# A change to a kernel

A Trainium2 kernel in Tile. Each change is traced through the code before it is run; then its result is given, and at the end why.

## The inputs

From the reference program:

~~~python
D_MODEL = 1024
BATCH = 1
SEQ = 4096
DEPTH = 1
DEC_BATCH = 8
DEC_SEQ = 4
PAST_LEN = 16384
PAGE_SIZE = 128
N_GROUPS = 4
GROUP_W = D_MODEL // N_GROUPS
MIX_W = N_GROUPS * GROUP_W
N_IN_BLOCKS = 12
IN_W = N_IN_BLOCKS * GROUP_W
SSM_CH = 16
SSM_GROUPS = GROUP_W // SSM_CH
SSM_STATE = 64
CONV_K = 3
HEAD_DIM = 64
SB_HEADS = GROUP_W // HEAD_DIM
SB_BIAS_INIT = -6.0
MEM_HEADS = 4
MEM_HEAD_DIM = GROUP_W // MEM_HEADS
N_MEM = 256
Q_BLOCK = 128
EPS = 1e-6
DT_MIN = 1e-3
DT_MAX = 1e-1
kernel_name = "hymba_s5_conv_stickbreak_mem_step"
~~~

The reference program's inputs, by name, type and shape:

~~~text
x_prompt: float32 [1, 4096, 1024]
x_sample: float32 [8, 4, 1024]
cache_sb_k: float32 [1280, 1, 128, 4, 64]
cache_sb_v: float32 [1280, 1, 128, 4, 64]
state_ssm_re: float32 [8, 1, 16, 64]
state_ssm_im: float32 [8, 1, 16, 64]
state_conv: float32 [8, 1, 2, 256]
cache_mem_k: float32 [8, 1, 256, 4, 64]
cache_mem_v: float32 [8, 1, 256, 4, 64]
page_table: int32 [8, 128]
mem_prompt: float32 [1, 256, 1024]
norm_g: float32 [1, 1024]
w_in: float32 [1, 1024, 3072]
w_out: float32 [1, 1024, 1024]
group_norm_g: float32 [1, 4, 256]
ssm_lambda_re: float32 [1, 16, 64]
ssm_lambda_im: float32 [1, 16, 64]
ssm_b_re: float32 [1, 16, 64, 16]
ssm_b_im: float32 [1, 16, 64, 16]
ssm_c_re: float32 [1, 16, 16, 64]
ssm_c_im: float32 [1, 16, 16, 64]
ssm_log_dt: float32 [1, 16]
ssm_d: float32 [1, 256]
ssm_w_glu: float32 [1, 256, 256]
conv_w: float32 [1, 3, 256]
sb_bias: float32 [1, 4]
w_mem_kv: float32 [1, 1024, 512]
final_norm_g: float32 [1024]
~~~

## The kernel

This version passes the check below. Parts that the changes do not touch are left out, as marked.

~~~python
import math
from contextlib import ExitStack
import concourse.bass as bass
import concourse.tile as tile
from concourse import mybir
from concourse._compat import with_exitstack
# ... lines 7 to 12 stand in the diff
PSUM = bass.MemoryType.PSUM
DRAM = bass.MemoryType.DRAM
SEQ, DM, GW = 4096, 1024, 256
KT = DM // 128
CH = 512
NCH = SEQ // CH
EPS = 1e-6
A_U, A_G, B_B, B_C, B_X, B_G, C_Q, C_K, C_V, C_G, M_Q, M_G = range(12)
def dap(ap, off, dims):
    return bass.AP(tensor=ap.tensor, offset=ap.offset + off, ap=dims)
@with_exitstack
def hymba_kernel(ctx: ExitStack, tc: tile.TileContext, x_p, x_s, cache_k, cache_v, s_re, s_im, s_conv,
# ... lines 25 to 31 left out
    mm, tr = nc.tensor.matmul, nc.tensor.transpose
    V, S, P, SP = nc.vector, nc.scalar, nc.gpsimd, nc.sync
    def act(out, in_, f=AF.Copy, **kw):
        return S.activation(out, in_, f, **kw)
    def tt(eng, out, a, b, op):
        return eng.tensor_tensor(out=out, in0=a, in1=b, op=op)
    cst = ctx.enter_context(tc.tile_pool(name="cst", bufs=1))
    dram = ctx.enter_context(tc.tile_pool(name="dram", bufs=1, space=DRAM))
    qscr = dram.tile([2, GW, SEQ], F32, name="qscr")
    kscr = dram.tile([2, GW, SEQ], F32, name="kscr")
    vscr = dram.tile([8, 2, 128, 4, 128], F32, name="vscr")
    gscr = dram.tile([GW, SEQ], F32, name="gscr")
    ascr = dram.tile([GW, SEQ], F32, name="ascr")
    mscr = [dram.tile([4, 128, 8, 128], F32, name=f"mscr{i}") for i in range(8)]
    hscr = dram.tile([32, 12 * GW], F32, name="hscr")
    yscr = dram.tile([8, 4, GW], F32, name="yscr")
    cscr = dram.tile([8, 6, GW], F32, name="cscr")
    PW = 5 * 128 + 2 * 129
    pack_d = dram.tile([128, 16, PW], F32, name="pack_d")
    ident = cst.tile([128, 128], F32, name="ident")
# ... lines 52 to 58 left out
    b4 = cst.tile([128, 4], F32, name="b4")
    nb4 = cst.tile([128, 4], F32, name="nb4")
# ... lines 61 to 64 left out
    def small_loads():
        SP.dma_start(b4, dap(sb_bias, 0, [[0, 128], [1, 4]]))
# ... lines 67 to 69 left out
    def biases():
        V.tensor_scalar(nb4, b4, -1.0, None, op0=ALU.mult)
        for h in range(4):
            V.tensor_copy(bdc[32 * h:32 * h + 32, 0:1], b4[32 * h:32 * h + 32, h:h + 1])
        V.tensor_scalar(bdc[:, 1:2], bdc[:, 0:1], -1.0, None, op0=ALU.mult)
    ycs = cst.tile([32, GW], F32, name="ycs")
    carry = cst.tile([128, 16], F32, name="carry")
    V.memset(carry, 0.0)
    bg = []
    def finish(g):
        for _ in g:
            pass
        if g in bg:
            bg.remove(g)
    def run_bg(skip=None):
        for g in list(bg):
            if g is not skip and next(g, "end") == "end":
                bg.remove(g)
    p1 = ExitStack()
    sb = p1.enter_context(tc.tile_pool(name="sb1", bufs=1))
    sx = ctx.enter_context(tc.tile_pool(name="sx", bufs=1, side="right"))
    ps = p1.enter_context(tc.tile_pool(name="ps1", bufs=1, space=PSUM))
    def ev(dt=F32, name="ev"):
        return sb.tile([128, 512], dt, tag="ev", name=name, bufs=5)
    def m4(name, shape=(128, 2, 512)):
        return sb.tile(list(shape), F32, tag="m4", name=name, bufs=5)
    def m8(name, shape=(128, 2, 1024)):
        return sb.tile(list(shape), F32, tag="m8", name=name, bufs=1)
    def trp(name="trp"):
        return ps.tile([128, 4, 128], F32, tag="tr", name=name, bufs=2)
    def msp(name="msp"):
        return ps.tile([128, 512], F32, tag="ms", name=name, bufs=2)
    ngr = sb.tile([128, DM], F32, name="ngr")
    wgl = cst.tile([128, 2, GW], F32, name="wgl")
    def consts():
        jp = ev(I32)[:, 0:128]
        P.iota(jp, pattern=[[1, 128]], base=0, channel_multiplier=-1)
        V.tensor_scalar(ident, jp, 0.0, None, op0=ALU.is_equal)
        t1 = ev()[:, 0:128]
        V.tensor_scalar(jmat, jp, 64.0, None, op0=ALU.is_equal)
# ... lines 110 to 115 left out
        tt(V, sel, ident[:, 0:33:32], ident[:, 64:97:32], ALU.add)
    def masks():
        pi = ev(I32)[:, 0:2]
        P.iota(pi[:, 0:1], pattern=[[0, 1]], base=0, channel_multiplier=1)
        pf = ev()[:, 0:5]
        pi, pj = pi[:, 0:1], pi[:, 1:2]
        V.tensor_scalar(pj, pi, 15, 2, op0=ALU.bitwise_and, op1=ALU.logical_shift_right)
        V.tensor_copy(pf[:, 0:1], pj)
        V.tensor_scalar(pj, pi, 5, None, op0=ALU.logical_shift_right)
        V.tensor_copy(pf[:, 1:2], pj)
        V.tensor_scalar(pj, pi, 3, None, op0=ALU.bitwise_and)
        V.tensor_copy(pf[:, 2:3], pj)
        V.tensor_scalar(pj, pi, 16, None, op0=ALU.bitwise_and)
# ... lines 129 to 136 left out
    def x_stats(x, n=128, then=lambda f: f()):
        ss = sb.tile([128, 4], F32, tag="ss", name="ss", bufs=4)
        for k in range(2):
            act(ev()[0:n], x[0:n, k * 512:(k + 1) * 512], AF.Square, accum_out=ss[0:n, k:k + 1])
        tt(V, ss[0:n, 0:1], ss[0:n, 0:1], ss[0:n, 1:2], ALU.add)
        V.tensor_scalar(ss[0:n, 0:1], ss[0:n, 0:1], 1.0 / DM, EPS, op0=ALU.mult, op1=ALU.add)
        tt(P, ss[0:n, 2:3], ss[0:n, 0:1], nhalf[0:n, 0:1], ALU.pow)
        then(lambda: V.scalar_tensor_tensor(x[0:n], x[0:n], ss[0:n, 2:3], ngr[0:n], op0=ALU.mult, op1=ALU.mult))
    xq = {}
    def x_tile(name="xt", dt=F32):
        return sx.tile([128, DM], dt, tag="xt", name=name, bufs=4)
# ... lines 148 to 150 left out
    def x_split(i, k4):
# ... lines 152 to 154 left out
        for k in range(4):
            tr(t[:, k, :], xs[:, (k4 * 4 + k) * 128:(k4 * 4 + k + 1) * 128], ident)
        hi = xh[:, k4 * 4:k4 * 4 + 4, 0, t0:t0 + 128]
        act(hi, t)
        tt(V, xh[:, k4 * 4:k4 * 4 + 4, 1, t0:t0 + 128], t, hi.bitcast(F32), ALU.subtract)
    def w_load(col):
        stg = sb.tile([128, KT, 128], F32, tag="stg", name="stg", bufs=2)
        SP.dma_start(stg, w_in[col // 128])
        return stg
    def w_split(stg, eng):
        whl = sb.tile([128, 2, KT, 128], F32R, tag="whl", name="whl", bufs=2)
        act(whl[:, 0], stg)
        lows.append(lambda: tt(eng, whl[:, 1], stg, whl[:, 0].bitcast(F32), ALU.subtract))
        return whl[:, 0], whl[:, 1]
    def proj(w, xh, o, t0, t1, between):
        hi, lo = w
        n = 4 if t1 - t0 > 256 else 2
        b = 4 - n
        for k in range(KT):
            mm(o[:, t0:t1], hi[:, k, :], xh[:, k, 0, t0:t1], start=(k == 0), stop=False)
            mm(o[:, t0:t1], hi[:, k, :], xh[:, k, 1, t0:t1], start=False, stop=False)
            mm(o[:, t0:t1], lo[:, k, :], xh[:, k, 0, t0:t1], start=False, stop=(k == KT - 1))
            if (k + 1) % (KT // n) == 0 and k + 1 < KT:
# ... lines 178 to 181 left out
    xsT = smpt[:, 0:256].rearrange("p (k n) -> p k n", k=KT)
    def sample_load():
        xt = x_tile()
        SP.dma_start(xt[0:32, :], x_s.rearrange("s t d -> (s t) d"))
        return xt
    def sample_x(xt):
        ti = ev(I32)[:, 0:128]
        P.iota(ti, pattern=[[0, 4], [1, 32]], base=128, channel_multiplier=-1)
        V.tensor_scalar(ti, ti, 31, None, op0=ALU.bitwise_and)
        V.tensor_scalar(rsum, ti, 0.0, None, op0=ALU.is_equal)
        x_stats(xt, 32)
    def sample_turn(xt):
        t = trp("xT")
        for k in range(KT):
            tr(t[:, k // 4, k % 4 * 32:k % 4 * 32 + 32], xt[0:32, k * 128:(k + 1) * 128], ident[0:32, 0:32])
        V.tensor_copy(smpt[:, 0:256], t[:, 0:2, :].rearrange("p a b -> p (a b)"))
    def sample_proj(stg, blk, ft):
        o = msp("sp")
        for k in range(KT):
# ... lines 201 to 204 left out
        soon.append(lambda: soon.append(lambda: soon.append(lambda: sample_sum(part, blk, ft))))
    def sample_sum(part, blk, ft):
        o = msp("ss")
        mm(o[:, 0:128], rsum, part, start=True, stop=True)
        if C_Q <= blk <= C_V:
            hq_done.append(blk)
            dst = hq[:, blk - C_Q, ft * 128:(ft + 1) * 128]
        else:
            dst = sb.tile([128, 128], F32, tag=f"r{ft + 1}", name="dst", bufs=1)
        act(dst, o[:, 0:128])
        if blk == C_Q:
            soon.append(lambda: dec_ready(ft))
        soon.append(lambda: SP.dma_start(hscr[:, blk * GW + ft * 128: blk * GW + ft * 128 + 128], dst[0:32]))
    def silu(o, then):
        sg = ev()
        act(sg, o, AF.Sigmoid)
# ... lines 221 to 224 left out
        soon.append(rest)
# ... lines 226 to 230 left out
    def merge_gen(Y, b, c, sqs):
        so = msp("so")
# ... lines 233 to 255 left out
    def split_store(o, dst, ft, tok):
        hi = ev(F32R)
        act(hi, o)
        soon.append(lambda: split_rest(o, hi, dst, ft, tok))
    def split_rest(o, hi, dst, ft, tok):
        lo = ev(F32R)
# ... lines 262 to 264 left out
    def natural_gen(f, ft, tok, dsts):
# ... lines 266 to 271 left out
        for d in dsts:
            dst = vscr[tok // 512, ft] if d is None else \
# ... lines 274 to 279 left out
        return sb.tile(list(shape), F32, name=name)
# ... lines 281 to 297 left out
        V.tensor_scalar(out, out, 1.0, None, op0=ALU.add)
        ki = kis_
        V.tensor_scalar(k, k, 127.0, None, op0=ALU.add)
        V.tensor_copy(ki, k)
        V.tensor_scalar(ki, ki, 23, None, op0=ALU.logical_shift_left)
# ... lines 303 to 316 left out
    def ssm_setup():
# ... lines 318 to 320 left out
        def T(name, n=1):
            used[0] += n
            return pad[:, used[0] - n:used[0], :].rearrange("p a b -> p (a b)")
# ... lines 324 to 358 left out
        sn, sh, cs = T("sn"), T("sh"), T("cs")
        act(sn, r, AF.Sin)
        act(sh, r, AF.Sin, scale=0.5)
# ... lines 362 to 383 left out
        V.tensor_scalar(fhi, f8, 16384.0, None, op0=ALU.mult)
# ... lines 385 to 390 left out
        bri, bir, b1, b2, bu, x1, x2 = (big[:, q, :].rearrange("p (g c) -> p g c", g=16) for q in range(7))
        for dst, top, bot in ((bri, b_re, b_im), (bir, b_im, b_re)):
# ... lines 393 to 480 left out
        return sb.tile([128, PW], F32, tag="pkt", name=name, bufs=3)
    def rotations():
        it = ev()[:, 0:129]
        P.iota(it, pattern=[[1, 129]], base=0, channel_multiplier=0, allow_small_or_imprecise_dtypes=True)
# ... lines 485 to 505 left out
    def ssm_gen(ufs, sc):
# ... lines 507 to 523 left out
        for ft in range(2):
# ... lines 525 to 537 left out
            for k in range(9):
                if pend is not None:
                    pk_, ub_, pp, kk = pend
# ... lines 541 to 561 left out
                xt = trp("xx")
# ... lines 563 to 565 left out
                cs, sn = pkt[:, 640:769], pkt[:, 769:898]
# ... lines 567 to 591 left out
        hp = msp("hp")
# ... lines 593 to 663 left out
        for hp in range(2):
            for i in range(2):
                tr(t[:, 2 * hp + i, :], mk[:, 0, i, hp * 128:(hp + 1) * 128], ident)
        for hp in range(2):
# ... lines 668 to 670 left out
    def mem_gen(mq, Y, hp):
        pts, mxs = [], []
        def scale(t):
# ... lines 674 to 684 left out
        def score(t):
# ... lines 686 to 688 left out
            mx = sb.tile([128, 8], F32, tag="mx", name="mx", bufs=4)
# ... lines 690 to 692 left out
            for h in range(2):
                act(p[:, h, :], s2[:, h * 256:(h + 1) * 256], AF.Exp, scale=0.125, bias=mx[:, 2 + h:3 + h],
                    accum_out=mx[:, 4 + h:5 + h])
# ... lines 696 to 748 left out
    U_G = 2
    NU = 32 // U_G
# ... lines 751 to 760 left out
        P.iota(io, pattern=[[0, 1]], base=0, channel_multiplier=1)
        V.tensor_scalar(io, io, 31, None, op0=ALU.bitwise_and)
# ... lines 763 to 772 left out
        P.indirect_dma_start(out=kq[j], out_offset=None, in_=ck_rows,
                             in_offset=bass.IndirectOffsetOnAxis(ap=idxk[:, u // NU, gg:gg + 1], axis=0))
# ... lines 775 to 799 left out
        P.iota(ti, pattern=[[0, 32], [1, 4]], base=128, channel_multiplier=-1)
        V.tensor_scalar(ti, ti, 3, None, op0=ALU.bitwise_and)
        V.tensor_scalar(lq, ti, 0.0, None, op0=ALU.is_equal)
        for o_ in oms:
# ... lines 804 to 807 left out
        P.iota(ti, pattern=[[0, 4], [1, 32]], base=0, channel_multiplier=-1)
        perm_o = ev()[0:16, 0:128]
        V.tensor_scalar(perm_o, ti, 0.0, None, op0=ALU.is_equal)
        P.iota(ti, pattern=[[4, 4], [100, 2], [0, 4], [1, 4]], base=0, channel_multiplier=-1)
        V.tensor_scalar(pt2, ti, 0.0, None, op0=ALU.is_equal)
# ... lines 813 to 820 left out
    def dec_q(ft):
        qt = sb.tile([128, 128], F32, tag="qT", name="qt", bufs=1)
# ... lines 823 to 826 left out
    def dec_new():
        big = m4("new", (128, 1024))[0:32]
        used = [0]
        def T(name, w):
            used[0] += w
            return big[:, used[0] - w:used[0]]
        qT, kT = T("qT", 256), T("kT", 256)
# ... lines 834 to 842 left out
        bt, om, tx, mk, wt = T("bt", 128), T("om", 128), T("tx", 132), T("mk", 32), qT[:, 0:128]
# ... lines 844 to 849 left out
        P.affine_select(out=mk, in_=mk, pattern=[[-1, 32]], compare_op=ALU.is_gt, fill=0.0, base=0,
                        channel_multiplier=1)
        m3 = mk.rearrange("p (s t) -> p s t", s=8)
        P.affine_select(out=m3, in_=m3, pattern=[[4, 8], [0, 4]], compare_op=ALU.is_gt, fill=0.0, base=4,
                        channel_multiplier=-1)
# ... lines 855 to 877 left out
        P.affine_select(out=sm, in_=sm, pattern=[[-4, 8]], compare_op=ALU.is_ge, fill=0.0, base=0,
                        channel_multiplier=1)
        P.affine_select(out=sm, in_=sm, pattern=[[4, 8]], compare_op=ALU.is_gt, fill=0.0, base=4,
                        channel_multiplier=-1)
# ... lines 882 to 891 left out
    def dec_end(s, to, tend):
        ob = osb
# ... lines 894 to 898 left out
        V.tensor_scalar(t4, hmask, tend, None, op0=ALU.mult)
# ... lines 900 to 913 left out
    def decode():
        nu = 8 * NU
        n = U_G * nu
        W = U_G * 128
# ... lines 918 to 924 left out
                kts[j] = sb.tile([128, 1024], F32, tag="kT", name="kT", bufs=2)
# ... lines 926 to 934 left out
        to = wt = wT = None
        Ts = {}
        for j in range(n + 6):
# ... lines 938 to 940 left out
            if g == 0 and 1 <= u <= nu:
                c = u - 1
                om = oms[c % 2]
                T = Ts[c] = sb.tile([128, W + 1], F32, tag="dT", name="dT", bufs=3)
                V.tensor_tensor_scan(T[:, ::-1], om[:, ::-1], om[:, ::-1],
                                     1.0 if c % NU == 0 else Ts[c - 1][:, 0:1], op0=ALU.mult, op1=ALU.bypass)
                wt = sb.tile([128, W], F32, tag="dw", name="dw", bufs=2)
# ... lines 948 to 956 left out
            if g == 0 and 2 <= u <= nu + 1:
                c = u - 2
                s, w = divmod(c, NU)
                if w == 0:
                    to = ps.tile([128, GW], F32, tag="dO", name="dO", bufs=1)
# ... lines 962 to 968 left out
            if g == 1 and 1 <= u <= nu:
                for k in range(U_G):
                    tr(t[:, k, :], wt[:, k * 128:(k + 1) * 128], ident)
                wT = sb.tile([128, 4, U_G, 16], F32, tag="dwT", name="dwT", bufs=2)
# ... lines 973 to 976 left out
            if g == 1 and j < n:
                om = oms[u % 2]
                bt = sb.tile([128, W], F32, tag="dbt", name="dbt", bufs=1)
                act(om[:, 0:W].rearrange("p (g i x) -> p g x i", g=U_G, x=4), zv, AF.Sigmoid, scale=-0.125,
                    bias=bdc[:, 1:2])
                act(bt.rearrange("p (g i x) -> p g x i", g=U_G, x=4), zv, AF.Sigmoid, scale=0.125, bias=bdc[:, 0:1])
    qst_t, kst_t, vt_t = {}, {}, {}
# ... lines 984 to 986 left out
        qst_t[qc, hp] = t
    def load_keys(qc, hp, kb, t):
        SP.dma_start(t.bitcast(F32), kscr[:, hp * 128:(hp + 1) * 128, kb * 512:(kb + 1) * 512].rearrange("l p n -> p l n"))
        kst_t[qc, hp, kb] = t
    xh = sb.tile([128, KT, 2, 512], F32R, name="xh")
    dec = dict(gen=None, acc=0.0)
    def dec_step(k):
        dec["acc"] += k
        while dec["gen"] is not None and dec["acc"] >= 1.0:
            dec["acc"] -= 1.0
            if next(dec["gen"], "end") == "end":
                dec["gen"] = None
    RATE = 1.42
    sl_ = dict(k=0, now=[])
    fast = []
    def slot():
# ... lines 1003 to 1007 left out
        if k == 1:
            sl_["now"] = list(bg)
        for n, g in enumerate(sl_["now"]):
            if (n % 2 == k // 2 or g in fast) and g in bg and next(g, "end") == "end":
                bg.remove(g)
# ... lines 1013 to 1017 left out
    seq = [(c,) + x for c in range(NCH) for x in (order1 if 0 < c < NCH - 1 else order7 if c else order0)]
    stgs, whls, pjs, ufs = {}, {}, {}, {}
    st = {}
    def w_fetch(i):
        if i < len(seq):
            _, blk, ft = seq[i]
            stgs[i] = w_load(blk * GW + ft * 128)
# ... lines 1025 to 1027 left out
    def w_sample(i):
        stg = stgs.pop(i)
# ... lines 1030 to 1032 left out
    def x_job():
        if jobs:
            x_split(*jobs.pop(0))
    def catch_up():
        for _ in range(len(soon)):
            soon.pop(0)()
    def between(b):
        catch_up()
        if lows and b >= 1:
            lows.pop(0)()
        slot()
        x_job()
    def part(i, t0, t1):
        if i not in pjs:
            pjs[i] = ps.tile([128, 512], F32, tag="pj", name="pj", bufs=2)
        proj(whls[i], xh, pjs[i], t0, t1, between)
    hq_done = []
    def dec_ready(ft):
        dec_q(ft)
        if ft:
            dec["gen"] = decode()
    def post(i):
        c, blk, ft = seq[i]
        o = pjs.pop(i)
# ... lines 1057 to 1060 left out
        elif blk in (C_K, C_V):
# ... lines 1062 to 1065 left out
            bg.append(natural_gen(f, ft, tok, [o_k2] if blk == C_K else [o_v2, None]))
        elif blk == A_U:
# ... lines 1068 to 1070 left out
            if c % 2 and ft:
# ... lines 1072 to 1075 left out
                st["ssm"] = ssm_gen(dict(ufs), c // 2)
                bg.append(st["ssm"])
                if c == NCH - 1:
                    fast.append(st["ssm"])
        elif blk == M_Q:
            mq = sb.tile([128, 512], F32, tag="mq", name="mq", bufs=2)
            act(mq, o)
            if ft == 0:
# ... lines 1084 to 1088 left out
                bg.append(chain(st["mem"]))
            st["mem"].append(mem_gen(mq, st["Ym"], ft))
        elif blk == B_C:
            conv_c(o, ft, c)
        elif blk == B_X:
            conv_x(o, ft, c)
        elif blk == B_B:
# ... lines 1096 to 1098 left out
        elif blk in (B_G, M_G):
# ... lines 1100 to 1105 left out
            def gated(sl, sq=st["sq"]):
                sq[ft] = gate(Y[:, ft, :], sl, b, ft)
                if ft:
                    bg.append(merge_gen(Y, b, c, sq))
# ... lines 1110 to 1115 left out
    SP.dma_start(ngr, dap(norm_g, 0, [[0, 128], [1, DM]]))
# ... lines 1117 to 1124 left out
    lows.pop(0)()
# ... lines 1126 to 1138 left out
    bg.append(dec_consts())
# ... lines 1140 to 1144 left out
    def new_keys():
        while len(hq_done) < 6:
# ... lines 1147 to 1150 left out
    while i < len(seq):
        c, k = divmod(i, npc)
        if k in (0, npc - 2):
            for z in range(2):
                for j in range(2):
# ... lines 1156 to 1160 left out
                    if i == z == 0 and j == 1:
                        sample_turn(xst)
                        dec_index()
                        fast.append(first())
                        bg.extend(fast + [new_keys()])
# ... lines 1166 to 1172 left out
                    new = [4 * c + 2, 4 * c + 3] if (k, z, j) == (0, 0, 0) else \
                        [4 * c + 4, 4 * c + 5] if (k, z, j) == (npc - 2, 1, 0) and c + 1 < NCH else []
# ... lines 1175 to 1184 left out
        else:
# ... lines 1186 to 1188 left out
            if 14 <= k < 18 and c + 1 < NCH:
                x_load(4 * c - 10 + k)
            if 17 <= k < 21 and c + 1 < NCH:
                x_stats(xq[4 * c - 13 + k], then=soon.append)
            if c == NCH - 1 and k == 18:
                load_q(0, 0)
                load_keys(0, 0, 0, x_tile("k0", F32R).rearrange("p (l n) -> p l n", l=2))
            part(i, 0, 512)
            post(i)
            slot()
            i += 1
    catch_up()
    catch_up()
    while bg or dec["gen"] is not None:
        run_bg()
        dec_step(1.0)
# ... lines 1205 to 1234 stand in the diff
    def wout_gen():
        for k in range(KT):
            stg = sb.tile([128, DM], F32, tag="x2", name="stg2", bufs=2)
            SP.dma_start(stg, w_out[0, k * 128:(k + 1) * 128, :])
# ... lines 1239 to 1311 stand in the diff
            act(sq, ya[0], AF.Square)
            sqs2.append(sq)
            if hp == 1:
                bg.append(merge_c(qc, y, list(sqs2)))
                sqs2.clear()
    sqs2 = []
    done_c = set()
    def merge_c(qc, y, sq):
        so = mtf("so")
        for ft in range(2):
            for hf in range(2):
                r = 64 * ft + 32 * hf
                mm(so[r:r + 32, 0:256], ones32, sq[ft][:, hf * 256:hf * 256 + 256], start=True, stop=True)
        ssb = ev2()[:, 0:256]
        act(ssb, so[:, 0:256])
        for ft in range(2):
            sl = ev2()
            SP.dma_start(sl, gscr[ft * 128:(ft + 1) * 128, qc * 512:(qc + 1) * 512])
            V.scalar_tensor_tensor(y[:, ft, :], y[:, ft, :], gnc[:, 4 + ft:5 + ft], sl, op0=ALU.mult, op1=ALU.mult)
        yield
        tp = mtf("rt")
# ... lines 1333 to 1336 left out
        V.tensor_scalar(rr, tp[:, 0:4], 1.0 / GW, EPS, op0=ALU.mult, op1=ALU.add)
        tt(P, rr, rr, nhalf[:, 0:4], ALU.pow)
        yield
        yield
        bc = mtf("bc")
        for t in range(4):
            tr(bc[:, t * 128:(t + 1) * 128], rr[:, t:t + 1].to_broadcast([128, 128]), ident)
        for ft in range(2):
            tt(V, y[:, ft, :], y[:, ft, :], bc, ALU.mult)
            SP.dma_start(mscr[qc][:, :, 4 + ft, :].rearrange("t p n -> p t n"),
                         y[:, ft, :].rearrange("p (t n) -> p t n", t=4))
# ... lines 1348 to 1354 stand in the diff
            for k in range(KT):
# ... lines 1356 to 1377 stand in the diff
        xt = sb.tile([128, DM], F32, tag="x2", name="xt2", bufs=2)
        SP.dma_start(xt, x_p[0, t * 128:(t + 1) * 128, :])
        yield
        mt = sb.tile([128, KT, 2, 128], F32R, tag="mt", name="mt", bufs=2)
        act(mt[:, :, 0, :], mr)
        tt(V, mt[:, :, 1, :], mr, mt[:, :, 0, :].bitcast(F32), ALU.subtract)
        yield
        yield from out_unit(mt, xt, 128, o_yp[0, t * 128:(t + 1) * 128, :])
    ost = dict(t=0, gen=None, nxt=None, acc=0.0, done=0, split=False)
    def out_ready():
        if ost["nxt"] is None and ost.get("sample") is not None:
            ost["nxt"] = out_sample(ost.pop("sample"))
            next(ost["nxt"])
        if ost["nxt"] is None and ost["t"] < 4 * NCH and ost["t"] // 4 in done_c:
            ost["nxt"] = out_tile(ost["t"])
            next(ost["nxt"])
            ost["t"] += 1
    def out_step(n):
        ost["acc"] += n
        while ost["acc"] >= 1.0:
            if ost["gen"] is None:
                if ost["nxt"] is None:
                    out_ready()
                    ost["acc"] = min(ost["acc"], 1.0)
                    return ost["nxt"] is not None
                ost["gen"], ost["nxt"] = ost["nxt"], None
                if not ost["split"]:
                    next(ost["gen"])
                ost["split"] = False
# ... lines 1407 to 1413 stand in the diff
                ost["gen"] = None
        return True
    def sample_gen():
        def T(shape=(32, GW), name="g1"):
            return sb.tile(list(shape), F32, tag="g1", name=name, bufs=8)
        def T2K(shape, name="g2"):
            return sb.tile(list(shape), F32, tag="g2", name=name, bufs=3)
        def hload(blk):
            t = T()
            SP.dma_start(t, hscr[:, blk * GW:(blk + 1) * GW])
            return t
        msT = sb.tile([128, KT, 32], F32, tag="msT", name="msT", bufs=1)
        def merge(y, b, gblk):
            g, q, gn = hload(gblk), T(), T()
            SP.dma_start(gn, dap(gng, b * GW, [[0, 32], [1, 256]]))
            r = sb.tile([32, 2], F32, tag="smr", name="smr", bufs=2)
            yield
            act(q, y, AF.Square, accum_out=r[:, 0:1])
            V.tensor_scalar(r[:, 0:1], r[:, 0:1], 1.0 / GW, EPS, op0=ALU.mult, op1=ALU.add)
            tt(P, r[:, 1:2], r[:, 0:1], nhalf[0:32, 0:1], ALU.pow)
            act(q, g, AF.Sigmoid)
# ... lines 1435 to 1439 left out
            t = mtp()
            for k in range(2):
                tr(t[:, k, 0:32], y[:, k * 128:(k + 1) * 128], ident[0:32, 0:32])
            V.tensor_copy(msT[:, 2 * b:2 * b + 2, :], t[:, 0:2, 0:32])
# ... lines 1444 to 1454 left out
        for j in range(3):
            sh, cw = T(), T()
            SP.dma_start(cw, dap(conv_w, j * GW, [[0, 32], [1, 256]]))
# ... lines 1458 to 1471 left out
        t = mtp()
        tr(t[:, 0, :], h0r.rearrange("p a b -> p (a b)"), ident)
# ... lines 1474 to 1476 left out
        for q in range(8):
            for z in range(2):
# ... lines 1479 to 1485 left out
                t = mtp()
                for g in range(2):
                    tr(t[:, g, 0:8], us[:, g].rearrange("s j c -> s (j c)"), ident[0:8, 0:8])
# ... lines 1489 to 1493 left out
        for q in range(8):
# ... lines 1495 to 1498 left out
            t = mtp()
            for k in range(2):
# ... lines 1501 to 1506 left out
                mm(o, ident, hl[:, 0, g, :], start=False, stop=False)
# ... lines 1508 to 1515 left out
        t = mtp()
        tr(t[:, 0, :], hn.rearrange("p s g -> p (s g)"), ident)
# ... lines 1518 to 1525 left out
        V.tensor_scalar(a, a, 0.044715, 1.0, op0=ALU.mult, op1=ALU.add)
        tt(V, a, a, y, ALU.mult)
        act(a, a, AF.Sigmoid, scale=2.0 * math.sqrt(2.0 / math.pi))
        tt(V, y, y, a, ALU.mult)
        yield
        t = mtp()
        for k in range(2):
            tr(t[:, k, 0:32], y[:, k * 128:(k + 1) * 128], ident[0:32, 0:32])
# ... lines 1534 to 1536 left out
        o = mtf("glu")
        for k in range(2):
            mm(o[0:32, 0:GW], yT[:, k, :], wgl[:, k, :], start=(k == 0), stop=(k == 1))
        act(a, o[0:32, 0:GW], AF.Sigmoid)
        yield
        tt(V, y, y, a, ALU.mult)
        yield from merge(y, 0, A_G)
        q = hload(M_Q)
        yield
        t = mtp()
        for k in range(2):
            tr(t[:, k, 0:32], q[:, k * 128:(k + 1) * 128], ident[0:32, 0:32])
        qT = T((128, 2, 32))
        V.tensor_copy(qT, t[:, 0:2, 0:32])
# ... lines 1551 to 1557 stand in the diff
            m_ = mqs[s % 2]
            for h in range(4):
                r = slice(h % 2 * 64, h % 2 * 64 + 64)
                if s >= 2:
                    V.memset(m_[r, h, 4 * s - 8:4 * s - 4], 0.0)
                V.tensor_copy(m_[r, h, 4 * s:4 * s + 4], qT[r, h // 2, 4 * s:4 * s + 4])
            yield
            t = mtp()
            for hp in range(2):
                for i in range(2):
                    tr(t[:, 2 * hp + i, :], km[:, i, hp * 128:(hp + 1) * 128], ident)
# ... lines 1569 to 1582 stand in the diff
        t = mtp()
        for i in range(2):
            tr(t[:, i, :], p[:, i * 128:(i + 1) * 128], ident)
        pT = T((128, 8, 2, 16))
        for i in range(2):
            V.tensor_copy(pT[:, :, i, :].rearrange("p s (h q) -> p h s q", h=4),
                          t[:, i, :].rearrange("p (h s q) -> p h s q", h=4, s=8))
        e2 = T((128, 48))
        V.memset(e2, 0.0)
        for k in range(4):
            V.tensor_scalar(e2[:, 16 + 4 * k:20 + 4 * k], e_big[:, 28:32], pmask[:, k:k + 1], None, op0=ALU.mult)
        yield
        obs = []
        vms = {}
        def vload(s):
            if s < 8:
                vms[s] = T2K((128, 2, GW))
                SP.dma_start(vms[s], cmem_v[s, 0].rearrange("(i p) h d -> p i (h d)", p=128))
        vload(0)
# ... lines 1602 to 1618 stand in the diff
            obs.append(ob)
        yield
        o = mtf("ym")
        for z in range(2):
            mm(o[0:32, 0:GW], e2[:, 16 - 16 * z:48 - 16 * z], obs[z], start=(z == 0), stop=(z == 1))
        y = T()
        V.tensor_copy(y, o[0:32, 0:GW])
        yield from merge(y, 3, M_G)
        ost["sample"] = msT
    def out_sample(msT):
        xt = sb.tile([128, DM], F32, tag="x2", name="xt_s", bufs=2)
        SP.dma_start(xt[0:32], x_s.rearrange("s t d -> (s t) d"))
        yield
        mt = sb.tile([128, KT, 2, 128], F32R, tag="mt", name="mt_s", bufs=2)
        V.memset(mt.bitcast(F32), 0.0)
        act(mt[:, :, 0, 0:32], msT)
# ... lines 1635 to 1677 stand in the diff
        'cache_mem_k', 'cache_mem_v', 'page_table', 'mem_prompt', 'norm_g', 'w_in', 'w_out', 'group_norm_g',
        'ssm_lambda_re', 'ssm_lambda_im', 'ssm_b_re', 'ssm_b_im', 'ssm_c_re', 'ssm_c_im', 'ssm_log_dt', 'ssm_d',
        'ssm_w_glu', 'conv_w', 'sb_bias', 'w_mem_kv', 'final_norm_g']
_OUTS = [(1, 4096, 1024), (8, 4, 1024), (1, 1, 4096, 4, 64), (1, 1, 4096, 4, 64), (1, 1, 16, 64), (1, 1, 16, 64),
         (1, 1, 2, 256), (1, 1, 256, 4, 64), (1, 1, 256, 4, 64), (8, 1, 4, 4, 64), (8, 1, 4, 4, 64),
         (8, 1, 16, 64), (8, 1, 16, 64), (8, 1, 2, 256)]
def _lay(name, a):
    if name in ('w_in', 'w_mem_kv'):
        return a.reshape(KT, 128, -1, 128).transpose(2, 1, 0, 3)
    return a
def kernel(**inputs):
# ... lines 1689 to 1695 left out
    for name in _INS:
        a = _np.ascontiguousarray(_lay(name, inputs[name]))
        arrays[f"in_{name}_dram"] = a
        args.append(nc.dram_tensor(f"in_{name}_dram", a.shape, _mybir.dt.from_np(a.dtype), kind="ExternalInput").ap())
    for i, shape in enumerate(_OUTS):
        args.append(nc.dram_tensor(f"out_{i}_dram", shape, _mybir.dt.float32, kind="ExternalOutput").ap())
# ... lines 1702 to 1705 left out
~~~

## The check

Each version is built for the chip and then run in the instruction-level simulator with its race detector on. The run must end, and the outputs must be finite and agree with the reference within bounds. A version can fail by a data race, a semaphore race, a deadlock, NaN or inf, wrong values, a read of memory that it has not written, or a refusal by the build. The simulator fills memory that was never written with NaN and refuses most reads of bytes that still belong to an earlier tile. Tile gives a tile its slot at its first write; tiles of one tag take their slots in the order in which the code first writes them, while other ready work may be reordered; a deadlock over slots is found when the kernel is built. The race detector takes semaphore waits and drains, with what follows from them, as order. Queue order serves between TensorE's matmuls and transposes, except in the row-tile case below; on another engine it does not order a compute instruction's write after an earlier compute instruction's read, whatever the distance. It also counts as data races, when nothing orders them, two engines on one PSUM bank and 32-partition quadrant, reads included; two matmuls from different row tiles of one tiling mode into one bank and quadrant; and two Pool instructions in which different Q7 cores both read or both write the same 16 partitions, the cores being counted from each operand's start partition. A wait on an engine's compute instruction covers its earlier compute instructions. Most reads of SBUF or PSUM bytes last written under another tensor's name are refused, padding included.

## Change 1, to the kernel above

~~~diff
--- before.py
+++ after.py
@@ -7,6 +7,7 @@
 F32 = mybir.dt.float32
 F32R = mybir.dt.float32r
 I32 = mybir.dt.int32
+BF16 = mybir.dt.bfloat16
 AF = mybir.ActivationFunctionType
 ALU = mybir.AluOpType
 AX = mybir.AxisListType
@@ -1205,30 +1206,29 @@
     p1.close()
     sb = ctx.enter_context(tc.tile_pool(name="sb2", bufs=1, reuse_waits="tile"))
     ps = ctx.enter_context(tc.tile_pool(name="ps2", bufs=1, space=PSUM, reuse_waits="tile"))
-    for tag, n, w in (("mt", 2, 2048), ("fg", 1, 1024), ("msT", 1, 256), ("yb", 2, 1024), ("x2", 2, 1024),
+    for tag, n, w in (("mt", 2, 2048), ("fg", 1, 1024), ("msT", 1, 256), ("x2", 2, 1024),
                       ("ev2", 4, 512), ("g1", 8, 256), ("rr2", 2, 32)):
         sb.tile([128, w], F32, tag=tag, name=tag, bufs=n)
     def ev2(dt=F32, name="ev2"):
         return sb.tile([128, 512], dt, tag="ev2", name=name, bufs=4)
     def wop(name="wo"):
         if ost.get("tail"):
-            return ps.tile([128, 512], F32, tag="z", name=name, bufs=3)
+            return ztile(name)[:, 0, :]
         return ps.tile([128, 512], F32, tag="wo", name=name, bufs=1)
     def wtp(name="wt"):
-        return ps.tile([128, 4, 128], F32, tag="wt", name=name, bufs=3)
-    def mtp(name="m2"):
-        return ps.tile([128, 4, 128], F32, tag="wt", name=name, bufs=3)
+        return ps.tile([128, 4, 128], F32, tag="wt", name=name, bufs=2)
+    mtp = wtp
+    def ztile(name="z"):
+        return ps.tile([128, 2, 512], F32, tag="z", name=name, bufs=2)
     def mtf(name):
         return mtp(name).rearrange("p a b -> p (a b)")
     blocks = [(qc, hp, kb) for qc in range(NCH) for hp in range(2) for kb in range(qc, -1, -1)]
     def load_v2(qc, hp, kb, eng=SP):
-        v = sb.tile([128, 4, 128], F32, tag="vt2", name="vt2", bufs=3)
+        v = sb.tile([128, 4, 128], F32, tag="vt2", name="vt2", bufs=2)
         eng.dma_start(v, vscr[kb, hp])
         vt_t[qc, hp, kb] = v
     def load_kv(*b):
-        load_keys(*b, sb.tile([128, 2, 512], F32R, tag="kst", name="kst", bufs=3))
-        load_v2(*b)
-    load_v2(*blocks[0], P)
+        load_keys(*b, sb.tile([128, 2, 512], F32R, tag="kst", name="kst", bufs=2))
     wo = sb.tile([128, KT, 2, DM], F32R, name="wo")
     fg = sb.tile([128, DM], F32, tag="fg", name="fg", bufs=1)
     SP.dma_start(fg, dap(fin_g, 0, [[0, 128], [1, DM]]))
@@ -1239,73 +1239,97 @@
             act(wo[:, k, 0, :], stg)
             tt(V, wo[:, k, 1, :], stg, wo[:, k, 0, :].bitcast(F32), ALU.subtract)
             yield
-    om2 = [sb.tile([128, 513], F32, name=f"om2_{i}") for i in range(2)]
+    idr = sb.tile([128, 128], F32R, name="idr")
+    maskr = sb.tile([128, 128], F32R, name="maskr")
+    V.tensor_copy(idr, ident)
+    mkf = ev2()[:, 0:128]
+    V.memset(mkf, 0.0)
+    P.affine_select(out=mkf, in_=mkf, pattern=[[-1, 128]], compare_op=ALU.is_gt, fill=-1e30, base=0,
+                    channel_multiplier=1)
+    V.tensor_copy(maskr, mkf)
+    om2 = [sb.tile([128, 2, 513], F32, name=f"om2_{i}") for i in range(2)]
     for o_ in om2:
-        V.memset(o_[:, 512:513], 1.0)
+        V.memset(o_[:, :, 512:513], 1.0)
     cy = sb.tile([128, 8], F32, name="cy")
     ya = {}
     Yc = {}
-    def stage_a(i, qc, hp, kb, qt):
-        ks = kst_t[qc, hp, kb]
-        diag = kb == qc
-        n = (qt + 1) * 128 if diag else 512
-        ws = []
-        qs = qst_t[qc, hp]
-        zs = [ps.tile([128, 512], F32, tag="z", name="z", bufs=3) for h in range(2)]
-        for lq_, lk in ((0, 0), (0, 1), (1, 0)):
-            for h in range(2):
-                r = slice(64 * h, 64 * h + 64)
-                mm(zs[h][:, 0:n], qs[r, lq_, qt * 128:(qt + 1) * 128], ks[r, lk, 0:n],
-                   start=(lq_ + lk == 0), stop=(lq_ == 1))
-        for h in range(2):
-            z, hd = zs[h], 2 * hp + h
-            om = om2[h]
-            T = sb.tile([128, 513], F32, tag="T2", name="T2", bufs=2)
-            c = cy[:, 2 * qt + h:2 * qt + h + 1]
-            bt = sb.tile([128, 512], F32, tag="bt2", name="bt2", bufs=4)
-            act(om[:, 0:n], z[:, 0:n], AF.Sigmoid, scale=-0.125, bias=nb4[:, hd:hd + 1])
-            act(bt[:, 0:n], z[:, 0:n], AF.Sigmoid, scale=0.125, bias=b4[:, hd:hd + 1])
+    def blocks_of(qc, kb, qp):
+        return (2 * qp + 1, 2 * qp + 2) if kb == qc else (4, 4)
+    def scores(qc, hp, kb, qp):
+        qs, ks, diag = qst_t[qc, hp], kst_t[qc, hp, kb], kb == qc
+        nb = blocks_of(qc, kb, qp)
+        zs = [ztile() for h in range(2)]
+        for j in range(2):
+            n, q0 = 128 * nb[j], (2 * qp + j) * 128
+            for lq_, lk in ((0, 0), (0, 1), (1, 0)):
+                for h in range(2):
+                    r = slice(64 * h, 64 * h + 64)
+                    mm(zs[h][:, j, 0:n], qs[r, lq_, q0:q0 + 128], ks[r, lk, 0:n],
+                       start=(lq_ + lk == 0), stop=(lq_ == 1 and not diag))
+        if diag:
+            for j in range(2):
+                for h in range(2):
+                    mm(zs[h][:, j, 128 * nb[j] - 128:128 * nb[j]], idr, maskr, start=False, stop=True)
+        return zs
+    def stage_a(z, qc, hp, kb, qp, h):
+        diag, hd, om = kb == qc, 2 * hp + h, om2[h]
+        nb = blocks_of(qc, kb, qp)
+        T = sb.tile([128, 2, 513], F32, tag="T2", name="T2", bufs=2)
+        bt = sb.tile([128, 2, 512], F32, tag="bt2", name="bt2", bufs=4)
+        c = 4 * h + 2 * qp
+        for sign, to, b in ((-0.125, om, nb4), (0.125, bt, b4)):
             if diag:
-                P.affine_select(out=om[:, n - 128:n], in_=om[:, n - 128:n], pattern=[[-1, 128]],
-                                compare_op=ALU.is_gt, fill=1.0, base=0, channel_multiplier=1)
-                P.affine_select(out=bt[:, n - 128:n], in_=bt[:, n - 128:n], pattern=[[-1, 128]],
-                                compare_op=ALU.is_gt, fill=0.0, base=0, channel_multiplier=1)
-                if n < 512:
-                    V.memset(om[:, n:n + 1], 1.0)
-            o = om[:, 0:n + 1]
-            V.tensor_tensor_scan(T[:, 0:n + 1][:, ::-1], o[:, ::-1], o[:, ::-1],
-                                 1.0 if diag else c, op0=ALU.mult, op1=ALU.bypass)
-            if kb:
-                P.tensor_copy(c, T[:, 0:1])
-            tt(P if (2 * i + h) % 8 in (1, 5) else V, bt[:, 0:n], bt[:, 0:n], T[:, 1:n + 1], ALU.mult)
-            ws.append(bt)
-        return ws, n
-    wts, cnt = {}, [0]
-    def stage_b(qt, ws, n):
-        for h in range(2):
+                for j in range(2):
+                    n = 128 * nb[j]
+                    act(to[:, j, 0:n], z[:, j, 0:n], AF.Sigmoid, scale=sign, bias=b[:, hd:hd + 1])
+            else:
+                act(to[:, :, 0:512], z, AF.Sigmoid, scale=sign, bias=b[:, hd:hd + 1])
+        for j in range(2):
+            n = 128 * nb[j]
+            if n < 512:
+                V.memset(om[:, j, n:n + 1], 1.0)
+            o = om[:, j, 0:n + 1]
+            V.tensor_tensor_scan(T[:, j, 0:n + 1][:, ::-1], o[:, ::-1], o[:, ::-1],
+                                 1.0 if diag else cy[:, c + j:c + j + 1], op0=ALU.mult, op1=ALU.bypass)
+        if kb:
+            P.tensor_copy(cy[:, c:c + 2], T[:, :, 0])
+        if diag:
+            for j in range(2):
+                n = 128 * nb[j]
+                tt(P if j else V, bt[:, j, 0:n], bt[:, j, 0:n], T[:, j, 1:n + 1], ALU.mult)
+        else:
+            tt(P, bt, bt, T[:, :, 1:513], ALU.mult)
+        return bt
+    def stage_b(w, qc, hp, kb, qp, h):
+        nb = blocks_of(qc, kb, qp)
+        wT = sb.tile([128, 4, 2, 128], F32, tag="wT2", name="wT2", bufs=3)
+        for p in range((nb[1] + 1) // 2):
             t = wtp()
-            cnt[0] += 1
-            for k in range(n // 128):
-                tr(t[:, k, :], ws[h][:, k * 128:(k + 1) * 128], ident)
-            if qt % 2 == 0:
-                wts[h] = sb.tile([128, 4, 2, 128], F32, tag="wT2", name="wT2", bufs=4)
-            (act if h or cnt[0] % 8 == 1 else V.tensor_copy)(wts[h][:, 0:n // 128, qt % 2, :], t[:, 0:n // 128, :])
-        return dict(wts)
-    def stage_c(qc, hp, kb, qt, wTs):
-        if kb == qc and qt == 1:
+            done = []
+            for kk in range(2):
+                for j in range(2):
+                    if 2 * p + kk < nb[j]:
+                        k = 2 * p + kk
+                        tr(t[:, 2 * kk + j, :], w[:, j, k * 128:(k + 1) * 128], ident)
+                        done.append(2 * kk + j)
+            to = wT[:, 2 * p:2 * p + 2].rearrange("p k j n -> p (k j) n")
+            f = V.tensor_copy if h == 0 and p == 0 else act
+            for lo, hi in ([(0, 4)] if len(done) == 4 else [(0, 2), (3, 4)]):
+                f(to[:, lo:hi, :], t[:, lo:hi, :])
+        return wT
+    def stage_c(wTs, qc, hp, kb, qp):
+        if kb == qc and qp == 0:
             ya[0] = ps.tile([128, 512], F32, tag="ya", name="ya", bufs=1)
         v = vt_t[qc, hp, kb]
-        last = qt % 2 == 0
-        q1 = qt - 1 if last else qt
-        nk = q1 + 1 if kb == qc else 4
-        for k in range(2, nk) if last else range(min(nk, 2)):
-            q0 = q1 if kb == qc and k == nk - 1 else q1 - 1
+        nb = blocks_of(qc, kb, qp)
+        for k in range(nb[1]):
+            j0 = int(k >= nb[0])
             for h in range(2):
-                mm(ya[0][h * 64:h * 64 + 64, q0 * 128:(q1 + 1) * 128], v[:, k, h * 64:h * 64 + 64],
-                   wTs[h][:, k, q0 - q1 + 1:2, :].rearrange("p a b -> p (a b)"),
-                   start=(kb == qc and qt == 1 and k == 0), stop=(kb == 0 and k == nk - 1),
+                mm(ya[0][h * 64:h * 64 + 64, (2 * qp + j0) * 128:(2 * qp + 2) * 128], v[:, k, h * 64:h * 64 + 64],
+                   wTs[h][:, k, j0:2, :].rearrange("p a b -> p (a b)"),
+                   start=(kb == qc and qp == 0 and k == 0), stop=(kb == 0 and k == nb[1] - 1),
                    skip_group_check=True)
-        if kb == 0 and qt == 4:
+        if kb == 0 and qp == 1:
             y = Yc.setdefault(qc, sb.tile([128, 2, 512], F32, tag="Yc", name="Yc", bufs=1) if hp == 0 else None)
             act(y[:, hp, :], ya[0])
             sq = sb.tile([128, 512], F32, tag="sq2", name="sq2", bufs=2)
@@ -1348,7 +1372,6 @@
         yield
         done_c.add(qc)
     def out_unit(mt, xt, rows, dst):
-        yb = sb.tile([128, DM], F32, tag="yb", name="yb", bufs=2)
         for half in range(2):
             o = wop()
             cs = slice(half * 512, half * 512 + 512)
@@ -1356,22 +1379,23 @@
                 mm(o, mt[:, k, 0, :], wo[:, k, 0, cs], start=(k == 0), stop=False)
                 mm(o, mt[:, k, 0, :], wo[:, k, 1, cs], start=False, stop=False)
                 mm(o, mt[:, k, 1, :], wo[:, k, 0, cs], start=False, stop=(k == KT - 1))
-                if k == KT // 2 - 1:
+                if k % 2 and k < KT - 1:
                     yield
-            tt(V, yb[0:rows, cs], o[0:rows], xt[0:rows, cs], ALU.add)
+            tt(V, xt[0:rows, cs], o[0:rows], xt[0:rows, cs], ALU.add)
             if half == 0:
                 yield
-        bg.append(out_norm(yb, xt, rows, dst))
-    def out_norm(yb, xt, rows, dst):
+        bg.append(out_norm(xt, rows, dst))
+    def out_norm(xt, rows, dst):
         yield
         ss = sb.tile([128, 2], F32, tag="ss2", name="ss2", bufs=3)
-        act(xt[0:rows], yb[0:rows], AF.Square, accum_out=ss[0:rows, 0:1])
+        junk = sb.tile([128, DM], BF16, tag="ev2", name="junk", bufs=4)
+        act(junk[0:rows], xt[0:rows], AF.Square, accum_out=ss[0:rows, 0:1])
         V.tensor_scalar(ss[0:rows, 0:1], ss[0:rows, 0:1], 1.0 / DM, EPS, op0=ALU.mult, op1=ALU.add)
         tt(P, ss[0:rows, 1:2], ss[0:rows, 0:1], nhalf[0:rows, 0:1], ALU.pow)
         yield
-        V.scalar_tensor_tensor(yb[0:rows], yb[0:rows], ss[0:rows, 1:2], fg[0:rows], op0=ALU.mult, op1=ALU.mult)
-        yield
-        SP.dma_start(dst, yb[0:rows])
+        V.scalar_tensor_tensor(xt[0:rows], xt[0:rows], ss[0:rows, 1:2], fg[0:rows], op0=ALU.mult, op1=ALU.mult)
+        yield
+        SP.dma_start(dst, xt[0:rows])
     def out_tile(t):
         mr = sb.tile([128, KT, 128], F32, tag="mr", name="mr", bufs=1)
         SP.dma_start(mr, mscr[t // 4][t % 4])
@@ -1407,7 +1431,7 @@
                 out_ready()
             ost["acc"] -= 1.0
             ost["done"] += 1
-            if ost["done"] % 4 == 3 and ost["nxt"] is not None and not ost["split"]:
+            if ost["done"] % 8 == 6 and ost["nxt"] is not None and not ost["split"]:
                 next(ost["nxt"])
                 ost["split"] = True
             if next(ost["gen"], "end") == "end":
@@ -1551,7 +1575,7 @@
         mqs = [T((128, 4, 32)) for _ in range(2)]
         for m_ in mqs:
             V.memset(m_, 0.0)
-        so = ps.tile([128, 512], F32, tag="z", name="sms", bufs=3)
+        p = T((128, GW))
         for s in range(8):
             km = T2K((128, 2, GW))
             SP.dma_start(km, cmem_k[s, 0].rearrange("(i p) h d -> p i (h d)", p=128))
@@ -1569,14 +1593,18 @@
             kT = T2K((128, 2, GW))
             V.tensor_copy(kT.rearrange("p a (i m) -> p (a i) m", i=2), t)
             yield
+            so = mtf("sms")
             for h in range(4):
-                mm(so[32 * h:32 * h + 32, 0:GW], m_[:, h, :], kT[:, h // 2, :], start=(s == 0), stop=(s == 7),
-                   skip_group_check=True)
-        p = T((128, GW))
+                mm(so[32 * h:32 * h + 32, 0:GW], m_[:, h, :], kT[:, h // 2, :], start=True, stop=True)
+            if s:
+                tt(V, p, so[:, 0:GW], p, ALU.add)
+            else:
+                V.tensor_copy(p, so[:, 0:GW])
+        yield
         mx = sb.tile([128, 4], F32, name="smx")
-        V.tensor_reduce(mx[:, 0:1], so[:, 0:GW], axis=AX.X, op=ALU.max)
+        V.tensor_reduce(mx[:, 0:1], p, axis=AX.X, op=ALU.max)
         V.tensor_scalar(mx[:, 1:2], mx[:, 0:1], -0.125, None, op0=ALU.mult)
-        act(p, so[:, 0:GW], AF.Exp, scale=0.125, bias=mx[:, 1:2], accum_out=mx[:, 2:3])
+        act(p, p, AF.Exp, scale=0.125, bias=mx[:, 1:2], accum_out=mx[:, 2:3])
         V.reciprocal(mx[:, 3:4], mx[:, 2:3])
         V.tensor_scalar(p, p, mx[:, 3:4], None, op0=ALU.mult)
         yield
@@ -1602,17 +1630,16 @@
         vload(1)
         for z in range(2):
             yield
-            o = ps.tile([128, 512], F32, tag="z", name="smv", bufs=3)
+            ob = T((128, GW))
+            V.memset(ob, 0.0)
             for k in range(4):
                 s = 4 * z + k
                 vm = vms.pop(s)
                 vload(s + 2)
                 yield
+                o = mtf("smv")
                 for i in range(2):
                     mm(o[32 * k:32 * k + 16, 0:GW], pT[:, s, i, :], vm[:, i, :], start=(i == 0), stop=(i == 1))
-            ob = T((128, GW))
-            V.memset(ob, 0.0)
-            for k in range(4):
                 r = slice(32 * k, 32 * k + 16)
                 tt(V, ob[r].rearrange("p (h d) -> p h d", h=4), o[r, 0:GW].rearrange("p (h d) -> p h d", h=4),
                    hmask[r, :, None].to_broadcast([16, 4, 64]), ALU.mult)
@@ -1635,43 +1662,44 @@
         tt(V, mt[:, :, 1, 0:32], msT, mt[:, :, 0, 0:32].bitcast(F32), ALU.subtract)
         yield
         yield from out_unit(mt, xt, 32, o_ys.rearrange("s t d -> (s t) d"))
-    units = [(qc, hp, kb, qt) for (qc, hp, kb) in blocks for qt in range(4)]
+    units = [(qc, hp, kb, qp) for (qc, hp, kb) in blocks for qp in range(2)]
     nu = len(units)
     smp = sample_gen()
     bg.append(smp)
-    sa, sbq = {}, {}
-    LAG = 2
-    for i in range(nu + LAG + 2):
-        j = i - LAG
-        if 0 <= j < nu:
-            ws, n = sa.pop(j)
-            sbq[j] = stage_b(units[j][3], ws, n)
+    ws, wTs = {}, {}
+    def outs(i, parts):
         if i < nu:
-            qc, hp, kb, qt = units[i]
-            if qt == 0:
-                bi = i // 4
+            out_step(max(0.0, 8.0 * (4 * NCH - 5) - ost["done"]) / (nu - i) / parts)
+    for i in range(nu + 2):
+        if i >= 2:
+            wTs[i - 2, 1] = stage_b(ws.pop((i - 2, 1)), *units[i - 2], 1)
+        if i < nu:
+            qc, hp, kb, qp = units[i]
+            zs = scores(*units[i])
+            if qp == 0:
+                bi = i // 2
+                load_v2(*blocks[bi], SP if i else P)
                 if bi + 1 < len(blocks):
                     load_kv(*blocks[bi + 1])
                     if blocks[bi + 1][:2] != (qc, hp):
                         load_q(*blocks[bi + 1][:2])
-            sa[i] = stage_a(i, qc, hp, kb, qt)
+            ws[i, 0] = stage_a(zs[0], *units[i], 0)
+        outs(i, 2)
+        if 1 <= i <= nu:
+            wTs[i - 1, 0] = stage_b(ws.pop((i - 1, 0)), *units[i - 1], 0)
         if i < nu:
-            out_step(max(0.0, 4.0 * (4 * NCH - 5) - ost["done"]) / (nu - i))
-        if i == 5:
+            ws[i, 1] = stage_a(zs[1], *units[i], 1)
+        if i >= 2:
+            stage_c([wTs.pop((i - 2, h)) for h in range(2)], *units[i - 2])
+        outs(i, 1)
+        if i == 2:
             bg.append(wout_gen())
-        run_bg(smp if i < 10 or i % 2 else None)
-        if j >= 1:
-            qc, hp, kb, qt = units[j - 1] if j - 1 < nu else units[-1]
-            if qt % 2 and j - 1 < nu:
-                stage_c(qc, hp, kb, qt, sbq[j - 1])
-            elif j >= 2:
-                qc, hp, kb, qt = units[j - 2]
-                stage_c(qc, hp, kb, qt + 1, sbq[j - 2])
+        run_bg(smp if i < 5 else None)
     ost["tail"] = True
     while bg:
         run_bg()
-        out_step(1.0)
-    while out_step(1.0) or bg:
+        out_step(2.0)
+    while out_step(2.0) or bg:
         run_bg()
     assert ost["t"] == 4 * NCH and ost["gen"] is None
 _INS = ['x_prompt', 'x_sample', 'cache_sb_k', 'cache_sb_v', 'state_ssm_re', 'state_ssm_im', 'state_conv',
~~~

### Trace

1. Hunks in order.
   - A BF16 name is added.
   - Pool setup: tag "yb" goes. `wop` in the tail takes `ztile(name)[:, 0, :]`. "wt" drops from 3 to 2 buffers, and "z" becomes 2 buffers of [128, 2, 512]. "vt2" and "kst" drop to 2. `load_kv` loads keys only, and the early `load_v2` goes.
   - Attention: `idr`, `maskr` and a two-block `om2` are added; units become query pairs; `scores`, `stage_a`, `stage_b` and `stage_c` are rewritten.
   - Output: `xt` replaces `yb`, and a BF16 `junk` sits in tag "ev2". There are more yields, and `% 8 == 6`.
   - Sample: scores are summed into SBUF `p`, and the value products go to a "wt" tile per `k`.
   - Main loop: new order, lags and rates.

2. PSUM space. Before: wo 1, wt 3, z 3, ya 1, making 8 banks. After: wo 1, wt 2, z 2 × 2, ya 1, again 8. Each matmul writes at most `zs[h][:, j, 0:n]` with n ≤ 512, which is one bank.

3. SBUF change per partition.
   - Growth: om2 +4104, T2 +4104, bt2 +8192, idr and maskr +1024, making 17424.
   - Cuts: wT2 4096, kst 4096, vt2 2048, yb 8192, making 18432.
   - The sum shrinks by 1008 bytes. `junk` is 1024 × 2 = 2048 bytes, exactly the ev2 slot.

4. Mask. Is its sense right? `pattern=[[-1, 128]]`, `channel_multiplier=1`, `is_gt` keeps 0 where p − j > 0 and fills −1e30 elsewhere, the same condition that the old selects used. `mm(..., idr, maskr, start=False, stop=True)` adds identity.T @ mask. Masked scores become about −1e30; scaled by −0.125 the sigmoid is 1 (the old fill for om), and by 0.125 it is 0 (the old fill for bt). The products are finite, with 0 × −1e30 giving zero. `maskr` and `idr` are written as F32R by `V.tensor_copy` from written bytes.

5. Mask against the accumulation bits. Each (h, j) has its own bank, and its first matmul has `start=(lq_ + lk == 0)`. The mask lands on columns 128·nb−128 to 128·nb, inside 0:n, so their bits are set and it adds. The Trainium skill's PSUM page says that `last_mm` has no effect on the chip, so a stop over part of the columns changes no number. Whether a group check objects to a narrower closing matmul is not shown; other calls pass `skip_group_check`, this one does not. A small doubt remains open here.

6. Row tiles. Score matmuls of h=0 use rows 0–63 into `zs[0]`, those of h=1 rows 64–127 into `zs[1]`. These are different banks, so two row tiles of one mode never meet in one bank. The mask matmul uses all 128 rows, which is another tiling mode. When a z slot passes between heads, the Sigmoid reads stand between the two writers.

7. `stage_a`, diagonal with qp=0: nb=(1, 2), n=128 and 256. Acts fill om and bt to n, and the memset puts 1 at column n. The scan covers n+1 elements, all written. With qp=1, n=384 and 512; column 512 comes from `V.memset(o_[:, :, 512:513], 1.0)`, and full acts write only 0:512. Off the diagonal, one act reads all of z, two banks, with both j written over 512 columns; the advanced-details page allows several PSUM banks in one read.

8. Carry. c = 4h + 2qp, so h=1, qp=1 uses columns 6 and 7 of 8, with no overlap. `P.tensor_copy(cy[:, c:c + 2], T[:, :, 0])` takes the two scan ends. The first off-diagonal read follows a diagonal block with kb = qc > 0, which wrote cy. Pool touches only SBUF.

9. `stage_b`, nb=(1, 2): transposes to indices 0, 1, 3, with copies (0, 2) and (3, 4). nb=(3, 4): p=0 gives all four; p=1 gives 0, 1, 3. nb=(4, 4): two full groups. Index 2 is never read when unwritten. `stage_c` at k=1 with nb[0]=1 takes j0=1, and at k=3 with nb[0]=3 likewise, so the unwritten wT block is skipped.

10. `ya`. The start is at kb==qc, qp==0, k==0, on columns 0:256 of each head's two quadrants. It clears the whole bank's bits there. k=1 adds at 128:256. qp=1, k=0 has no start and finds clear bits at 256:512, so it overwrites. Later blocks add. The read comes at kb==0, qp==1, the last unit.

11. Slots in the loop at trip i.
    - wT2: (i−2, 0) is alive, then (i−2, 1) and (i−1, 0) are written before `stage_c(i−2)`. That is three, with three slots.
    - bt2: at most three of four.
    - z: two written, both consumed in the same trip.
    - vt2: block b is loaded at 2b and last read at 2b+3; block b+2 is loaded at 2b+4. Two suffice.
    - kst: block b+1 is loaded at trip 2b, after b−1 ended. Two suffice.
    - Trip 0 finds its keys from the earlier `load_keys(0, 0, 0, ...)`, and V comes by Pool before the use at trip 2. The last trip, i=145, does `stage_b` and `stage_c` of unit 143.

12. "wt" with two slots. `merge_c` and the shown sample pieces consume each tile soon after its transposes. A tile kept over a yield still leaves one slot for `stage_b`, and no shown user needs three. Some sample lines are left out.

13. Is `wo` filled before it is read? `wout_gen` enters at trip 2 and writes one k per `run_bg`, so k=7 comes at trip 9. `merge_c(0)` enters at trip 5; by its visible yields `done_c.add(0)` comes at trip 9, and `out_ready` at trip 10 at the earliest. Order holds, narrowly; extra hidden yields would only delay the reader.

14. x2. `xt` now lives until its store. The load for tile t+2 may be coded before the store of t. Does that close a cycle? The store needs Square, pow and multiply of t, with slots in ev2 and ss2; none of these waits on tile t+2's load. The load waits while the store, being ready work, can go ahead. The in-place `tt(V, xt[0:rows, cs], o[0:rows], xt[0:rows, cs], ALU.add)` has one PSUM input, which is legal. `accum_out` stays F32.

15. Step counts. Yields at k=1, 3, 5 in both halves plus one between make eight nexts, matching 8.0 and `% 8 == 6`. The two `next` calls before `out_unit` are unchanged. The tail loops until the queue is empty, so the assert holds.

16. Sample. `p` is copied whole at s=0 and added for s=1..7; `so` covers all four quadrants, each started. `ob` is cleared first, and only the 16 written rows of each `smv` are read. g1 holds qT, two mqs and p in the loop, well under 8. With the popped `vm`, vms makes three, the g2 count.

17. Weighing. No fault was found. The riskiest new access is the two-bank z with the mask added; `start=(lq_ + lk == 0)` per bank, with the mask inside 0:n, closes it for values. The remaining doubts are the group check of step 5 and the hidden sample lines under the smaller "wt". The forecast is a pass.

Verdict before the run: it passes the check (chance of passing: 77 in 100).

### Result

The version deadlocked.

~~~text
DeadlockException: Deadlock detected!
Tile xt2_25550 (needed by I-25551, InstDMACopy from kernel.py::1403) is waiting for a slot of tag 'x2' of pool 'sb2' (bufs=2); all of that tag's slots are held by xt2_25208, xt2_25240.
Tile wt_25681 (needed by I-25682, InstMatmult from kernel.py::1313) is waiting for a slot of tag 'wt' (without tag= or offset=, a tile's tag is its name) of pool 'ps2' (bufs=2); all of that tag's slots are held by rt_25672, wt_25625.
If the tiles on a line above must be live at the same time, raise bufs= for their tag or give some of them another tag.
  line 1730, in kernel: with _tile.TileContext(nc) as tc:
~~~

## Trying a fix

The x2 line is the root. Tiles 25208 and 25240 hold both slots; the load at line 1403 wants a third. Since `xt` replaced `yb`, only the store in `out_norm` frees a slot. `out_unit` puts that generator on `bg`, where the store needs four `run_bg` calls. But `out_step` switches generators and calls `out_ready` at once, so the load of tile t+2 is coded on SP before tile t's norm and store. Step 14 let the store overtake it. The wt line likely follows: `merge_c` needs its `sl` load on SP before Vector reaches `rt`; what holds `wt_25625` is not shown. A repair must code tile t's store before the next x2 load. More slots would need about four extra 4096-byte ones; 1008 bytes were saved. `out_sample` has the same slip.

~~~diff
--- before.py
+++ after.py
@@ -1372,4 +1372,9 @@
         yield
         done_c.add(qc)
+    norms = []
+    def x2_tile(name):
+        while norms:
+            finish(norms.pop(0))
+        return sb.tile([128, DM], F32, tag="x2", name=name, bufs=2)
     def out_unit(mt, xt, rows, dst):
         for half in range(2):
@@ -1385,5 +1390,6 @@
             if half == 0:
                 yield
-        bg.append(out_norm(xt, rows, dst))
+        norms.append(out_norm(xt, rows, dst))
+        bg.append(norms[-1])
     def out_norm(xt, rows, dst):
         yield
@@ -1400,5 +1406,5 @@
         mr = sb.tile([128, KT, 128], F32, tag="mr", name="mr", bufs=1)
         SP.dma_start(mr, mscr[t // 4][t % 4])
-        xt = sb.tile([128, DM], F32, tag="x2", name="xt2", bufs=2)
+        xt = x2_tile("xt2")
         SP.dma_start(xt, x_p[0, t * 128:(t + 1) * 128, :])
         yield
@@ -1654,5 +1660,5 @@
         ost["sample"] = msT
     def out_sample(msT):
-        xt = sb.tile([128, DM], F32, tag="x2", name="xt_s", bufs=2)
+        xt = x2_tile("xt_s")
         SP.dma_start(xt[0:32], x_s.rearrange("s t d -> (s t) d"))
         yield
~~~

At the load of tile t+2, `finish` has coded the norm and store of tile t, so at most tile t+1 still holds x2 and the slot wait rests on earlier code only. `finish` runs from `out_step`, never inside `run_bg`, and tolerates an ended generator. No space is added. `junk` takes one ev2 slot briefly beside `ssb`. The remaining risk is a wt tile held in left-out sample lines, or a later fault that the deadlock hid. Chance of passing: 73 in 100.

The patched version passed the check.

The run bears out that, with two "x2" slots, it is enough to code the store of `xt` before the load that takes its slot; the "x2" requests of `out_tile` and `out_sample` were patched together, so neither is proven alone. It was not run on a chip. The order of events behind the "wt" line remains a guess, resting partly on left-out lines. "about four extra" is false: about 2.25 steps a trip give one or two. The patch cures the fault, giving up most of the spread of `out_norm` over `run_bg` calls.

## Why change 1 failed

The rule comes from the check's text: a tag's tiles get slots in the order in which the code first writes them, and a deadlock over slots stops the build. Before the change `xt` ended at Square, on the second `next` of `out_norm`, at about 108/288 = 0.375 steps per trip, and `yb`, with two slots of its own, waited for the store.

On a chip. The build stops while the instructions are being ordered, so no program exists and nothing reaches a chip.

The trace in hindsight. Step 14 went wrong. It raised the right question, whether tile t+2's load is coded before the store of t, then closed it with "the store, being ready work, can go ahead". But the store is written after that load on SP, whose order `tc.manual_schedule` fixes, so even when ready it could not go ahead.

Counting would have shown the danger. The two `outs` calls ask for 0.75 + 1.5 = 2.25 steps in trip 0, against one `run_bg`, so the store's fourth resumption comes well after the next load: three live `xt` tiles against `bufs=2`. The messages do not show whether the norm of the older tile ran while the load waited; its store, written behind that load on SP, could not. Step 15's eight nexts are right but were not compared with `run_bg`. Step 17 then left "x2" out of the remaining doubts.

Step 12 judged "wt" alone and never joined it to "x2". The patched version keeps "wt" at two slots and passes. Step 5 named a possible group-check objection; the patched version keeps those matmuls, so it was no fault there. The space sums in steps 2 and 3 recount correctly.

To carry over. When a change makes a prefetched tile live longer, as here by merging two buffers, count in code order how many such tiles are open when the next load is written, using the new step and background rates. If that exceeds `bufs`, do not rely on reordering on an engine whose order `tc.manual_schedule` fixes; elsewhere, follow every slot and wait that the releasing chain still needs before relying on it.
